# A change to a kernel

A Trainium2 kernel in raw Bass. Each change is traced through the code before it is run; then its result is given, and at the end why.

## The inputs

From the reference program:

~~~python
D_MODEL = 1024
BATCH = 1
SEQ = 128
DEPTH = 2
DEC_BATCH = 1
DEC_SEQ = 256
PAST_LEN = 128
GRID_W = 64
N_EVEN = (DEPTH + 1) // 2
N_ODD = DEPTH // 2
EPS = 1e-6
Q_BLOCK = 128
ROPE_THETA = 10000.0
SSD_HEADS = 16
SSD_HEADDIM = 64
SSD_INNER = SSD_HEADS * SSD_HEADDIM
SSD_GROUPS = 2
SSD_STATE = 64
SSD_CONV = 3
SSD_CHUNK = 128
SSD_CONV_DIM = SSD_INNER + 2 * SSD_GROUPS * SSD_STATE
MLA_HEADS = 8
MLA_Q_LORA = 256
MLA_KV_LORA = 128
MLA_NOPE = 64
MLA_ROPE = 32
MLA_V = 64
MLA_QK = MLA_NOPE + MLA_ROPE
EVEN_SPLITS = (SSD_INNER,
               SSD_INNER + SSD_CONV_DIM,
               SSD_INNER + SSD_CONV_DIM + SSD_HEADS,
               SSD_INNER + SSD_CONV_DIM + SSD_HEADS + MLA_Q_LORA)
E_IN = EVEN_SPLITS[-1] + MLA_KV_LORA + MLA_ROPE
E_OUT = SSD_INNER + MLA_HEADS * MLA_V
GQA_HEADS = 16
GQA_KV_HEADS = 4
GQA_HEAD_DIM = 64
ODD_SPLITS = (GQA_HEADS * GQA_HEAD_DIM, (GQA_HEADS + GQA_KV_HEADS) * GQA_HEAD_DIM)
O_OUT = GQA_HEADS * GQA_HEAD_DIM
TOP_K = 2
~~~

The reference program's inputs, by name, type and shape:

~~~text
x_prompt: float32 [1, 128, 1024]
x_sample: float32 [1, 256, 1024]
c: float32 [1, 1024]
state_ssd_fwd: float32 [1, 1, 16, 64, 64]
state_ssd_bwd: float32 [1, 1, 16, 64, 64]
cache_mla_ckv: float32 [1, 1, 128, 128]
cache_mla_kpe: float32 [1, 1, 128, 32]
cache_gqa_k: float32 [1, 1, 128, 4, 64]
cache_gqa_v: float32 [1, 1, 128, 4, 64]
c_ctx: float32 [1024]
g_mix: float32 [2, 1024]
g_ffn: float32 [2, 1024]
w_ada: float32 [2, 1024, 6144]
b_ada: float32 [2, 6144]
w_router: float32 [1024, 16]
router_bias: float32 [16]
w_exp_gate: float32 [2, 16, 1024, 256]
w_exp_up: float32 [2, 16, 1024, 256]
w_exp_down: float32 [2, 16, 256, 1024]
w_in_even: float32 [1, 1024, 2736]
ssd_conv_w: float32 [1, 3, 1280]
ssd_conv_b: float32 [1, 1280]
ssd_a_log_fwd: float32 [1, 16]
ssd_a_log_bwd: float32 [1, 16]
ssd_dt_bias_fwd: float32 [1, 16]
ssd_dt_bias_bwd: float32 [1, 16]
ssd_d: float32 [1, 16]
ssd_norm: float32 [1, 1024]
mla_q_a_norm: float32 [1, 256]
mla_w_q_b: float32 [1, 256, 768]
mla_kv_a_norm: float32 [1, 128]
mla_w_kv_b: float32 [1, 128, 1024]
mla_q_norm: float32 [1, 96]
mla_k_norm: float32 [1, 96]
w_out_even: float32 [1, 1536, 1024]
w_in_odd: float32 [1, 1024, 1536]
gqa_q_norm: float32 [1, 64]
gqa_k_norm: float32 [1, 64]
w_out_odd: float32 [1, 1024, 1024]
~~~

## The kernel

This version passes the check below. Parts that the changes do not touch are left out, as marked.

~~~python
import math
from contextlib import ExitStack
import numpy as np
import concourse.bass as bass
from concourse import mybir
P = 128
D = 1024
DC = D // P
T = 384
NT = T // P
DEPTH = 2
EPS = 1e-6
HS, PS, NS = 16, 64, 64
HG = HS // 2
HM, NOPE, ROPE, VM = 8, 64, 32, 64
QM = NOPE + ROPE
HQ, HKV, HD = 16, 4, 64
# ... lines 18 to 20 left out
CONV_C = 10
SLOT = 3072
RING = 8
N_ADA, N_INE, N_OUTE, N_MOE, N_INO, N_OUTO = 16, 7, 4, 32, 4, 3
# ... lines 25 to 47 left out
def build(nc, small_d, x_d, w_d, y_d, stf_d, stb_d, ckv_d, kpe_d, gk_d, gv_d):
# ... lines 49 to 51 left out
    AX = mybir.AxisListType
    MUL, ADD, SUB, MAX, MIN, EQ = ALU.mult, ALU.add, ALU.subtract, ALU.max, ALU.min, ALU.is_equal
    ctx = ExitStack()
    with ctx:
        sb = lambda name, n: ctx.enter_context(nc.sbuf_tensor(name, [P, n], f32))
        sem = lambda name: ctx.enter_context(nc.semaphore(name))
# ... lines 58 to 62 left out
        U_SIZE = 15110
        U = sb("U", U_SIZE)
        ps = ctx.enter_context(nc.psum_tensor("ps", [P, 8, 512], f32))
# ... lines 66 to 69 left out
        ident, ones = sm("ident"), sm("ones")
        tri = [sm("tri_f"), sm("tri_b")]
        mask = [sm("mask_f"), sm("mask_b")]
        def region(base, *widths):
            out, at = [], base
            for w in widths:
                out.append(U[:, at:at + w])
                at += w
            assert at <= U_SIZE, at
            return out
        mod = [misc[:, 0:96], misc[:, 96:192]]
        condS = misc[:, 192:208]
        AB = misc[:, 208:240]
        ssd_r = misc[:, 240:241]
# ... lines 84 to 89 stand in the diff
        oTy3 = oTy.rearrange("p (c t) -> p c t", c=8)
        oTm3 = oTm.rearrange("p (c t) -> p c t", c=4)
        latT = lat.rearrange("p (c t) -> p c t", c=3)
# ... lines 93 to 96 left out
        dec = [oTm[:, 0:512], oTm[:, 512:1024]]
        xw = ytok = oTm[:, 0:1024]
        ytmp = oTm[:, 1024:1536]
# ... lines 100 to 122 stand in the diff
        xgT3 = xgT.rearrange("p (b n) -> p b n", b=NT)
        yacc3 = yacc.rearrange("p (b n) -> p b n", b=NT)
        rt48 = [rt[:, 48 * i:48 * i + 48] for i in range(12)]
# ... lines 126 to 135 left out
        names = """in_small in_x cond_ready ada_done mod_ready sq_ready ss_used r_ready h_ready ab_ready slot_used job_done
            free_act free_dve chain_dve chain_act xr_ready xr_used xc_raw xc_ready z_ready lat_copied
            dk_copied e_in e_mid dt_ready cum_copied e_cum
# ... lines 139 to 145 stand in the diff
        slot_full = [sem(f"slot_full{i}") for i in range(RING)]
        steps = "au_done sil_ready act_ready tr_done trc_ready dn_done acc_ready".split()
        MAIN = {n: sem(n) for n in steps}
        OVER = {n: sem("over_" + n) for n in steps}
        outs = {n: sem("stored_" + n) for n in ("y", "stf", "stb", "ckv", "kpe", "gk", "gv")}
        jobs = []
        def job(name, by):
# ... lines 153 to 168 stand in the diff
                job(("dk",), "D")
                for c in range(CONV_C):
# ... lines 171 to 226 left out
        index = {n: i for i, (n, _) in enumerate(jobs)}
        assert len(index) == len(jobs)
        emptied, _cnt = [], {"A": 0, "D": 0}
        for n, by in jobs:
            _cnt[by] += 1
# ... lines 232 to 237 stand in the diff
        TILE = [slice(P * t, P * t + P) for t in range(NT)]
        SEG = [slice(0, P), slice(P, T)]
        block = ctx.enter_context(nc.Block())
        @block.sync
        def _(sp):
            def load(n, at, wait):
                if wait is not None:
                    sp.wait_ge(S["slot_used"], wait)
# ... lines 246 to 253 left out
            sp.wait_ge(S["x_new"], 4 * DC)
            sp.dma_start(y_d, xT[:, :, :]).then_inc(outs["y"], 16)
            for n in outs:
                sp.wait_ge(outs[n], 16)
        @block.tensor
        def _(pe):
            at = [0]
            def fill(*name):
                j = at[0]
                assert jobs[j][0] == name, (jobs[j], name)
                if j >= RB:
                    by, n = emptied[j - RB]
                    pe.wait_ge(free_of[by], n)
                at[0] += 1
                return bank(j)
            def filled(ins):
                ins.then_inc(S["job_done"], 1)
            def slot(n):
                pe.wait_ge(slot_full[n % RING], 16 * (n // RING + 1))
                return ring[:, n % RING, :]
            def used(ins):
# ... lines 275 to 293 stand in the diff
                for k in range(DC):
                    ins = mm(b[:, 0:T], ones, hT[:, k, :], start=(k == 0), stop=(k == DC - 1))
                filled(ins)
            def project(name, out, lhs, rhs, n=DC):
# ... lines 298 to 347 stand in the diff
                        b = fill("out", l, sum(cols[:j]) + m)
                        ins = project("out", b[:, 0:T], lambda k: w[:, k, P * m:P * m + P], src, n_k)
                        filled(ins)
                    pe.drain().then_inc(S["slot_used"], 1)
            def moe(l):
# ... lines 353 to 372 left out
                for by in "AD":
                    pe.wait_ge(free_of[by], max([n for o, n in emptied[:at[0]] if o == by]))
# ... lines 375 to 377 left out
                with pe.Fori(0, NG) as g:
# ... lines 379 to 434 left out
                    for e in range(GS):
# ... lines 436 to 440 left out
                        if e:
                            down(e - 1, MAIN, (e - 1) % 2, 2, 4, GS, e - 1)
                            pe.drain().then_inc(S["slot_used"], 2)
# ... lines 444 to 455 left out
                    pe.drain().then_inc(S["slot_used"], 2)
# ... lines 457 to 473 left out
            for s in range(N_INE):
                w = slot(S_INE + s).rearrange("p (k n) -> p k n", k=DC)
                for m in range(3):
                    c = 3 * s + m
                    if c < 13:
                        b = fill("xbc", c) if c < CONV_C else fill("lat", c - CONV_C)
                        filled(project("in", b[:, 0:T], lambda k: w[:, k, P * m:P * m + P], lambda k: hT[:, k, :]))
                if s >= 4:
                    lo = P if s == 4 else 0
                    for t in range(NT):
# ... lines 484 to 490 stand in the diff
                ins = mm(b[:, 48 * d:48 * d + 48], tri[d], e96[3][:, 48 * d:48 * d + 48], start=True, stop=True)
            filled(ins)
            b = fill("tot")
            filled(mm(b[:, 0:96], ones, e96[3], start=True, stop=True))
            pe.wait_ge(S["xc_ready"], CONV_C)
            nfull = 0
            for i, (t, full) in enumerate(STEPS):
# ... lines 498 to 505 left out
                if full:
# ... lines 507 to 509 left out
                    base = 8 * nfull
# ... lines 511 to 517 left out
                    def diag(u):
                        q, d = u // 2, u % 2
                        pe.wait_ge(S["s_ready"], base + u + 1)
# ... lines 521 to 526 left out
                    cums(0)
                    for u in range(8):
# ... lines 529 to 537 stand in the diff
                            if d == 0:
                                pe.wait_ge(S["st_done"], 1 if t == 1 else 2)
# ... lines 540 to 549 left out
                for d in STATES[i]:
                    pe.wait_ge(S["xw_ready"], sum(len(x) for x in STATES[:i]) + STATES[i].index(d) + 1)
                    b = fill("st", i, d)
# ... lines 553 to 561 stand in the diff
                ins = mm(b[:, 0:T], ones, lsq[:, T * k:T * k + T], start=(k == 0), stop=(k == 1))
            filled(ins)
            b = fill("sl", 1)
# ... lines 565 to 578 left out
            for s in range(4):
                src = latT[:, 2, TILE[s]] if s < NT else sm("ckv_cache")
# ... lines 581 to 584 left out
                for hh in range(2):
                    b = fill("kT", s, hh)
                    for h in range(4):
                        ins = pe.transpose(b[0:QM, P * h:P * h + P], mkt[:, QM * (4 * hh + h):QM * (4 * hh + h) + QM], ident)
# ... lines 589 to 595 stand in the diff
            pe.wait_ge(S["h_ready"], 3)
            for s in range(N_INO):
# ... lines 598 to 601 left out
                pe.drain().then_inc(S["slot_used"], 1)
# ... lines 603 to 616 left out
            for c in range(4):
                ins = pe.transpose(b[:, P * c:P * c + P], gkt[:, P * c:P * c + P], ident)
            filled(ins)
            pe.wait_ge(S["qkT_ready"], 2 * (NT + 4) + 3 * NT + 1)
# ... lines 621 to 627 stand in the diff
        def _(act):
            n_chain, n_taken = [0], [0]
            mine = [j for j, (_, by) in enumerate(jobs) if by == "A"]
            def link(ins):
                n_chain[0] += 1
                ins.then_inc(S["chain_act"], 1)
                act.wait_ge(S["chain_act"], n_chain[0])
            def take(*name):
                j = mine[n_taken[0]]
                assert jobs[j][0] == name, (jobs[j], name)
                act.wait_ge(S["job_done"], j + 1)
                n_taken[0] += 1
                return bank(j)
            def emptied_by(ins):
                ins.then_inc(S["free_act"], 1)
            def after(name):
                act.wait_ge(S["job_done"], index[name] + 1)
            A = act.activation
# ... lines 646 to 651 left out
            A(condS, sm("cond"), ACT.Silu).then_inc(S["cond_ready"], 1)
            def norm(l, i):
                if l == 0 and i == 0:
                    act.wait_ge(S["in_x"], 16)
                else:
                    act.wait_ge(S["x_new"], DC * (2 * l + i))
                A(hT, xT[:, :, :], ACT.Square).then_inc(S["sq_ready"], 1)
                b = take("ss", l, i)
                link(A(rn, b[:, 0:T], ACT.Ln, bias=EPS, scale=1.0 / D))
# ... lines 661 to 689 stand in the diff
            def moe(l):
                norm(l, 1)
                b = take("rt", l)
                A(rt48[0], b[:, 0:48], ACT.Exp, scale=-1.0).then_inc(S["rt_exp"], 1)
                act.wait_ge(S["rt_exp"], l + 1)
                act.sem_inc(S["free_act"], 1)
                for n in ("gk", "gv") if l else ():
                    act.wait_ge(outs[n], 16)
# ... lines 698 to 701 left out
                with act.Fori(0, NG) as g:
                    def count(per_group, n):
                        return g * per_group + (per_group * NG * l + n)
                    def gather(b):
                        act.wait_ge(S["xg_done"], count(NT, b + 1))
                        act.copy(S_sb[:, T * b:T * b + T], ps[:, 3, 0:T])
                        act.copy(xg, ps[:, 4:6, :].rearrange("p a n -> p (a n)")).then_inc(S["xg_copied"], 1)
                        act.wait_ge(S["xgT_done"], count(NT, b + 1))
                        act.copy(xgT3[:, b, 512:1024], ps[:, 3, :]).then_inc(S["xgT_by_act"], 1)
                    def silu(M, at_, bank_, per, n):
                        act.wait_ge(M["au_done"], count(per, n + 1))
                        A(sil_of[at_], ps[:, bank_, 0:256], ACT.Silu).then_inc(M["sil_ready"], 1)
                    def turned_act(M, at_, bank_t, per, n):
                        act.wait_ge(M["tr_done"], count(per, n + 1))
                        act.copy(actT_of[at_], ps[:, bank_t, 0:256]).then_inc(M["trc_ready"], 1)
# ... lines 717 to 725 left out
                    for e in range(GS):
# ... lines 727 to 729 left out
                        for b in (1, 2):
# ... lines 731 to 734 left out
                            with act.Else():
                                for k in ("sil_ready", "trc_ready"):
                                    if n:
# ... lines 738 to 743 stand in the diff
                act.wait_ge(S["xc_raw"], c + 1)
                A(xc3[:, c, :], xc3[:, c, :], ACT.Silu, bias=convb[:, c:c + 1]).then_inc(S["xc_ready"], 1)
            act.wait_ge(S["h_ready"], 1)
            for c in range(CONV_C):
# ... lines 748 to 753 left out
                act.copy(xr[c % 2][:, 130:386], b[:, P:T]).then_inc(S["xr_ready"], 1)
                act.wait_ge(S["xr_ready"], c + 1)
                act.sem_inc(S["free_act"], 1)
# ... lines 757 to 759 left out
            for i, (lo, w) in enumerate([(0, 256), (256, 384), (640, 384)]):
                for t in range(NT):
# ... lines 762 to 764 left out
                    act.sem_inc(S["free_act"], 1)
# ... lines 766 to 768 left out
            A(e96[1], e96[1], ACT.Ln, bias=1.0).then_inc(S["e_mid"], 1)
# ... lines 770 to 772 left out
            A(e96[8], e96[6], ACT.Exp).then_inc(S["e_cum"], 1)
            nfull = 0
            ssdn = sm("ssd_norm")
            for i, (t, full) in enumerate(STEPS):
# ... lines 777 to 783 left out
                act.wait_ge(S["free_act"], emptied[index[("bt", i)]][1])
                act.sem_inc(S["xtok_ready"], 1)
                if full:
                    for g in range(2):
                        b = take("g", i, g)
                        emptied_by(act.copy(Gs2[g], b[:, 0:P]))
                    act.wait_ge(S["free_act"], emptied[index[("g", i, 1)]][1])
                    act.sem_inc(S["g_ready"], 1)
# ... lines 792 to 797 stand in the diff
                    for k in range(2):
                        b = take("yT", i, k)
# ... lines 800 to 803 left out
            for k, n in ((0, 2 * P), (1, P)):
                b = take("sl", k)
                link(A(lr[k], b[:, 0:T], ACT.Ln, bias=EPS, scale=1.0 / n))
                act.sem_inc(S["free_act"], 1)
                A(lr[k], lr[k], ACT.Exp, scale=-0.5).then_inc(S["lr_ready"], 1)
            mkt3 = mkt.rearrange("p (h n) -> p h n", h=HM)
            def turn_qk(name, i, out):
                for hh in range(2):
                    b = take(name, i, hh)
                    act.copy(out(hh), b[0:QM, :].rearrange("p (h n) -> p h n", h=4)).then_inc(S["qkT_ready"], 1)
                    act.wait_ge(S["qkT_ready"], 2 * (i + (NT if name == "kT" else 0)) + hh + 1)
                    act.sem_inc(S["free_act"], 1)
            for t in range(NT):
# ... lines 817 to 819 left out
                act.wait_ge(S["free_act"], emptied[index[("q", t, 1)]][1])
# ... lines 821 to 823 left out
            for s in range(4):
                for hh in range(2):
                    b = take("kv", s, hh)
                    b3 = b[:, :].rearrange("p (h n) -> p h n", h=4)
                    act.copy(mkt3[:, 4 * hh:4 * hh + 4, 0:NOPE], b3[:, :, 0:NOPE])
                    emptied_by(act.copy(mv3[:, KSLOT[s], 256 * hh:256 * hh + 256].rearrange("p (h n) -> p h n", h=4), b3[:, :, NOPE:P]))
                act.wait_ge(S["free_act"], emptied[index[("kv", s, 1)]][1])
# ... lines 831 to 837 stand in the diff
                for t in range(NT):
                    b = take("in", s, t)
                    if s == 1 and t == 0:
                        act.wait_ge(S["xr_used"], 2)
                    act.copy(qkv3[:, t, 384 * s:384 * s + 384], b[:, 0:384]).then_inc(S["qkv_ready"], 1)
                    act.wait_ge(S["qkv_ready"], NT * (s // 2) + t + 1)
                    act.sem_inc(S["free_act"], 1)
            n_t = [2 * (NT + 4)]
            def turn_gqa(out, *name):
                b = take(*name)
                n_t[0] += 1
                act.copy(out, b[:, :].rearrange("p (h n) -> p h n", h=4)).then_inc(S["qkT_ready"], 1)
                act.wait_ge(S["qkT_ready"], n_t[0])
                act.sem_inc(S["free_act"], 1)
            for t in range(NT):
                qk_rsqrt(NT + 4 + 2 * t, gss[:, 0:HQ], HD, HD ** -0.5)
                for k in range(2):
                    turn_gqa(gqT3[:, 4 * k:4 * k + 4, TILE[t]], "gqT", t, k)
# ... lines 856 to 862 stand in the diff
            n_chain, n_taken = [0], [0]
            mine = [j for j, (_, by) in enumerate(jobs) if by == "D"]
            def link(ins):
                n_chain[0] += 1
                ins.then_inc(S["chain_dve"], 1)
                dve.wait_ge(S["chain_dve"], n_chain[0])
            def take(*name):
                j = mine[n_taken[0]]
                assert jobs[j][0] == name, (jobs[j], name)
                dve.wait_ge(S["job_done"], j + 1)
                n_taken[0] += 1
                return bank(j)
            def emptied_by(ins):
                ins.then_inc(S["free_dve"], 1)
            def after(*name):
                dve.wait_ge(S["job_done"], index[name] + 1)
            tt, ts, stt = dve.tensor_tensor, dve.tensor_scalar, dve.scalar_tensor_tensor
            def spread(ap, n):
                return ap.unsqueeze(2).broadcast_to([ap.shape[0], ap.shape[1], n])
            def over(ap, n):
                return ap.unsqueeze(1).broadcast_to([ap.shape[0], n, ap.shape[1]])
            def cut(ap, n):
                return ap.rearrange("p (h n) -> p h n", h=n)
# ... lines 886 to 892 stand in the diff
                g = sm("g_ffn" if i else "g_mix")[:, DC * l:DC * l + DC]
                sc = mod[l][:, 16 * (3 * i + 1):16 * (3 * i + 2)]
                sh = mod[l][:, 16 * 3 * i:16 * (3 * i + 1)]
# ... lines 896 to 905 left out
            def residual(l, part, name):
                gt = mod[l][:, 16 * part:16 * part + 16]
                for c in range(DC):
# ... lines 909 to 911 left out
                    ins.then_inc(S["x_new"], 1)
                    dve.wait_ge(S["x_new"], DC * (2 * l + (part == 5)) + c + 1)
                    dve.sem_inc(S["free_dve"], 1)
# ... lines 915 to 925 left out
            def qk_norm(n_step, x, nh, n, gain, ss, tmp, cos, sin, rope_at):
                link(tt(tmp, x, x, MUL))
                dve.tensor_reduce(ss, tmp, AX.X, ADD).then_inc(S["qk_sq"], 1)
                dve.wait_ge(S["qk_r"], n_step + 1)
                link(tt(x, x, spread(ss, n), MUL))
# ... lines 931 to 963 stand in the diff
                cut3 = lambda ap: ap.rearrange("p (t n) -> p t n", t=NT)
                link(ts(s, rt48[0], 1.0, None, ADD))
                link(dve.reciprocal(s, s))
# ... lines 967 to 1002 left out
                dve.sem_inc(S["free_dve"], 1)
                dve.sem_inc(S["flags_ready"], 1)
            def moe(l):
                norm(l, 1)
                for n in ("gk", "gv") if l else ("ckv", "kpe"):
                    dve.wait_ge(outs[n], 16)
# ... lines 1009 to 1013 left out
                with dve.Fori(0, NG) as g:
                    def count(per_group, n):
                        return g * per_group + (per_group * NG * l + n)
                    def gather(b):
# ... lines 1018 to 1021 left out
                        dve.tensor_copy(gslot[:, GS * b:GS * b + GS], ps[:, 6, 0:GS]).then_inc(S["gslot_ready"], 1)
                        dve.wait_ge(S["xgT_done"], count(NT, b + 1))
                        dve.tensor_copy(xgT3[:, b, 0:512], ps[:, 2, :]).then_inc(S["xgT_by_dve"], 1)
                    def product(e, b, M, at_, bank_, per, n):
                        dve.wait_ge(M["sil_ready"], count(per, n + 1))
                        stt(act_of[at_], ps[:, bank_, 256:512], gslot[:, GS * b + e:GS * b + e + 1],
                            sil_of[at_], MUL, MUL).then_inc(M["act_ready"], 1)
# ... lines 1029 to 1080 left out
                dve.sem_inc(S["x_new"], DC)
# ... lines 1082 to 1091 left out
            dve.wait_ge(S["free_dve"], 1)
            dve.sem_inc(S["dk_copied"], 1)
            cw = sm("conv_w")
            for c in range(CONV_C):
# ... lines 1096 to 1099 left out
                stt(o, r[:, 2:387], cw[:, 2 * CONV_C + c:2 * CONV_C + c + 1], o, MUL, ADD).then_inc(S["xc_raw"], 1)
# ... lines 1101 to 1116 left out
            dve.wait_ge(S["free_dve"], emptied[index[("cum",)]][1])
# ... lines 1118 to 1120 left out
            dve.wait_ge(S["free_dve"], emptied[index[("tot",)]][1])
# ... lines 1122 to 1125 left out
            for i, (t, full) in enumerate(STEPS):
                dve.wait_ge(S["xtok_ready"], i + 1)
                col = lambda d: slice(48 * d + HS * t, 48 * d + HS * t + HS)
                if full:
                    base = 8 * nfull
                    for d in range(2):
                        link(tt(cut(xdt[d], HS), cut(xtok, HS), spread(e96[2][:, col(d)], PS), MUL))
                    def segment(u):
                        q, d = u // 2, u % 2
                        b = take("bc", i, u)
                        if u >= 2:
                            dve.wait_ge(S["diag_done"], base + u - 1)
# ... lines 1138 to 1141 left out
                        dve.wait_ge(S["seg_ready"], base + u + 1)
                        dve.sem_inc(S["free_dve"], 1)
                    def scores(u):
                        q, d = u // 2, u % 2
                        dve.wait_ge(S["dec_ready"], base + u + 1)
                        if u == 0:
                            dve.wait_ge(S["g_ready"], nfull + 1)
                        tt(cut(dec[d], 4), cut(dec[d], 4), over(Gs2[q // 2], 4), MUL).then_inc(S["s_ready"], 1)
# ... lines 1150 to 1154 left out
                    dve.wait_ge(S["diag_done"], base + 8)
                    link(tt(cut(ytok, HS), cut(xtok, HS), spread(sm("d_skip"), PS), MUL))
                    link(tt(ytok, ytok, ps[:, 5:7, :].rearrange("p a n -> p (a n)"), ADD))
                    if t:
                        for d in range(2):
                            for g in range(2):
                                b = take("off", i, d, g)
                                link(tt(cut(ytmp, 8), cut(b[:, 0:512], 8), spread(e96[5][:, 48 * d + HS * t + 8 * g:48 * d + HS * t + 8 * g + 8], PS), MUL))
                                dve.sem_inc(S["free_dve"], 1)
                                link(tt(ytok[:, 512 * g:512 * g + 512], ytok[:, 512 * g:512 * g + 512], ytmp, ADD))
                    dve.wait_ge(S["z_ready"], 3 * NT)
                    tt(ytok, ytok, zs3[:, t, :], MUL).then_inc(S["ysq_ready"], 1)
                    dve.wait_ge(S["ynorm_ready"], nfull + 1)
                    ts(ytok, ytok, ssd_r[:, 0:1], None, MUL).then_inc(S["ynormed"], 1)
                    after("yT", i, 1)
                    nfull += 1
                for d in STATES[i]:
# ... lines 1172 to 1184 left out
                    dve.sem_inc(S["free_dve"], 1)
                    dve.sem_inc(S["st_done"], 1)
                dve.sem_inc(S["xtok_used"], 1)
            tt(lsq, lat, lat, MUL).then_inc(S["lsq_ready"], 1)
# ... lines 1189 to 1195 left out
            for k in range(NT + 4):
                s = k - NT
                dve.wait_ge(S["qt_copied"], k + 1)
                if s >= 0:
                    kpe = dk3[:, s, HS:48] if s < NT else sm("kpe_cache")
                    link(dve.tensor_copy(mkt3[:, :, NOPE:QM], over(kpe, HM)))
                t = k if s < 0 else s
                on = t in (1, 2)
# ... lines 1204 to 1210 stand in the diff
            norm(1, 0)
            for n in ("ckv", "kpe", "stf", "stb"):
                dve.wait_ge(outs[n], 16)
# ... lines 1214 to 1218 left out
            dve.wait_ge(S["free_dve"], emptied[index[("in", 2, NT - 1)]][1])
# ... lines 1220 to 1231 left out
                    step += 1
            after("gkT", NT - 1)
# ... lines 1234 to 1240 stand in the diff
        def _(pool):
            pool.wait_ge(S["dk_copied"], 1)
            pool.dma_start(kpe_d, dk3[:, 0, HS:48]).then_inc(outs["kpe"], 16)
            pool.wait_ge(S["st_done"], 4)
            pool.dma_start(stf_d, h0[0]).then_inc(outs["stf"], 16)
            pool.dma_start(stb_d, h0[1]).then_inc(outs["stb"], 16)
            pool.wait_ge(S["latn_ready"], 1)
            pool.dma_start(ckv_d, latT[:, 2, 0:P]).then_inc(outs["ckv"], 16)
            pool.wait_ge(S["qk_ready"], NT + 4 + 2)
            pool.dma_start(gk_d, qkv3[:, 0, 1024:1280]).then_inc(outs["gk"], 16)
            pool.dma_start(gv_d, qkv3[:, 0, 1280:1536]).then_inc(outs["gv"], 16)
# ... lines 1252 to 1268 left out
        for kind, parts in (("cos_", cos), ("sin_", sin)):
# ... lines 1270 to 1289 left out
    c.update(g_mix=_chunks(a["g_mix"]), g_ffn=_chunks(a["g_ffn"]), b_ada=_chunks(a["b_ada"]),
             conv_w=_chunks(a["ssd_conv_w"]), conv_b=_chunks(a["ssd_conv_b"]), ssd_norm=_chunks(a["ssd_norm"]),
             q_a_norm=_chunks(a["mla_q_a_norm"]), kv_a_norm=_chunks(a["mla_kv_a_norm"]),
             cond=np.stack([a["c_ctx"].reshape(DC, P), a["c"].reshape(DC, P)], axis=-1).transpose(1, 0, 2).reshape(P, 2 * DC),
             q_norm=_rows(a["mla_q_norm"]), k_norm=_rows(a["mla_k_norm"]), gq_norm=_rows(a["gqa_q_norm"]), gk_norm=_rows(a["gqa_k_norm"]),
             router_bias=_rows(a["router_bias"]),
# ... lines 1296 to 1320 left out
    ins = [nc.dram_tensor(n, v.shape, mybir.dt.from_np(v.dtype), kind="ExternalInput").ap() for n, v in arrays.items()]
# ... lines 1322 to 1331 left out
~~~

## The check

Each version is built for the chip and then run in the instruction-level simulator with its race detector on. The run must end, and the outputs must be finite and agree with the reference within bounds. A version can fail by a data race, a semaphore race, a deadlock, NaN or inf, wrong values, a read of memory that it has not written, or a refusal by the build. The simulator fills memory that was never written with NaN and refuses most reads of bytes that still belong to an earlier tile.

## Change 1, to the kernel above

~~~diff
--- before.py
+++ after.py
@@ -84,6 +84,7 @@
         zs, xc, oTy, oTm, lat, dk, e_sm = region(0, 3072, CONV_C * 385, 3072, 1536, 1152, 144, 1000)
         TAIL = 3072 + CONV_C * 385 + 3072 + 1536 + 1152 + 144 + 1000
         rn, = region(TAIL, 384)
+        mod_row = [U[0:2, TAIL + 896:TAIL + 1280], U[0:2, TAIL:TAIL + 384]]
         xr = [region(TAIL + 387 * i, 387)[0] for i in range(2)]
         zs3 = zs.rearrange("p (t n) -> p t n", t=NT)
         xc3 = xc.rearrange("p (c t) -> p c t", c=CONV_C)
@@ -100,23 +101,23 @@
         s_b1, Gs, Btok = region(TAIL, 512, 256, 128)
         h0 = [sm("h0")[:, 0:512], sm("h0")[:, 512:1024]]
         Gs2 = [Gs[:, 0:128], Gs[:, 128:256]]
-        mkT, mv, mPb = region(0, HM * 512, 4 * HM * VM, 768)
+        mkT, mv = region(0, HM * 512, 4 * HM * VM)
         mkT3 = mkT.rearrange("p (h n) -> p h n", h=HM)
         mv3 = mv.rearrange("p (s n) -> p s n", s=4)
         mqT3 = hTt[:, :].rearrange("p (h n) -> p h n", h=HM)
         msq = e_sm[:, 0:768]
-        mnm, mrs = e_sm[:, 768:816], e_sm[:, 816:864]
-        mkt, mot = region(TAIL, HM * QM, HM * VM)
-        mss = e_sm[:, 864:872]
+        mss = e_sm[:, 768:776]
+        mkt, = region(TAIL, HM * QM)
+        m_att = region(3072 + CONV_C * 385 + 3072 + 1536, 4 * 384, 2 * 896, 24, 24)
         lsq = hTt[:, 0:1152]
         lr = [mkT[:, 0:384], mkT[:, 384:768]]
-        qkv, gkT, gPb, gPTb, oT, gkt, gsq, got, odd_sm = region(
-            0, NT * 1536, HKV * 512, 768, 768, 3072, 512, 1024, 1024, 200)
+        qkv, gkT, oT, gkt, gsq, gP, gPT, gnm, grs, gss = region(
+            0, NT * 1536, HKV * 512, 3072, 512, 1024, 4 * 384, 2 * 896, 48, 48, 16)
+        g_att = [gP, gPT, gnm, grs]
         qkv3 = qkv.rearrange("p (t n) -> p t n", t=NT)
         gkT3 = gkT.rearrange("p (h n) -> p h n", h=HKV)
         gqT3 = hTt[:, :].rearrange("p (h n) -> p h n", h=8)
         oT3 = oT.rearrange("p (c t) -> p c t", c=8)
-        gnm, grs, gss = odd_sm[:, 0:48], odd_sm[:, 48:96], odd_sm[:, 96:112]
         htok, xg, xgT, S_sb, sel, yacc, sil, act_b, actT, rt = region(
             0, NT * D, D, NT * D, NT * T, NT * P, NT * D, 512, 512, 512, 1100)
         htok3 = htok.rearrange("p (t n) -> p t n", t=NT)
@@ -139,7 +140,7 @@
             xtok_ready xtok_used xdt_ready g_ready seg_ready dec_ready s_ready diag_done xw_ready st_done
             ytok_ready ysq_ready ynorm_ready ynormed yT_ready ssd_done lsq_ready lr_ready latn_ready
             qt_copied qk_sq qk_r qk_ready kt_nope qkT_ready
-            max_ready p_ready pt_ready pv_done o_tok o_ready x_new
+            max_ready e_ready p_ready pt_ready pv_done o_ready x_new row_done row_copied
             qkv_ready rt_exp gates_ready flags_ready
             sel_ready xg_done xg_copied gslot_ready xgT_done xgT_by_act xgT_by_dve ysum_ready sc_done sc_used gcur_ready""".split()
         S = {n: sem(n) for n in names}
@@ -153,16 +154,14 @@
             jobs.append((name, by))
         STEPS = [(2, False), (1, True), (2, True), (0, True)]
         STATES = [(1,), (0,), (), (0, 1)]
+        AHEAD = 3
         def attention_jobs(kind, heads):
-            units = [(t, h) for t in range(NT) for h in range(heads)]
-            job((kind, "s", 0), "A")
-            for u in range(len(units)):
-                if u + 1 < len(units):
-                    job((kind, "s", u + 1), "A")
-                job((kind, "pT", u), "D")
-                if units[u][1] == heads - 1:
-                    for k in range(heads // 8):
-                        job((kind, "oT", units[u][0], k), "A")
+            n = NT * heads
+            for u in range(n + AHEAD):
+                if u < n:
+                    job((kind, "s", u), "A")
+                if u >= AHEAD:
+                    job((kind, "pT", u - AHEAD), "A")
         for l in range(DEPTH):
             job(("ss", l, 0), "A")
             if l == 0:
@@ -232,6 +231,7 @@
             emptied.append((by, _cnt[by]))
         free_of = {"A": S["free_act"], "D": S["free_dve"]}
         bank = lambda j: ps[:, j % RB, :]
+        ADA_AT = {(i, u): n for n, (i, u) in enumerate([(i, u) for i in (1, 2, 3) for u in (0, 1, 3, 5, 6, 7)][:N_ADA])}
         KSLOT = [0, 2, 3, 1]
         KEYS = [(0, 128), (128, 384), (128, 384)]
         XC0 = [0, 129, 257]
@@ -275,19 +275,32 @@
                 ins.then_inc(S["slot_used"], 1)
             mm = pe.matmul
             def ada(l, j):
+                n = N_ADA * l + j
                 if j == 0:
                     pe.wait_ge(S["cond_ready"], 1)
                     if l:
                         pe.wait_ge(S["mod_ready"], l)
                 w = slot((S_ADA1 if l else S_ADA0) + j).rearrange("p (k n) -> p k n", k=DC)
+                row = ps[0:2, 7 if l else 6 + j % 2, 0:384]
+                if l and j:
+                    turn_row(l, j - 1)
+                elif j >= 2:
+                    pe.wait_ge(S["row_copied"], n - 1)
+                for k in range(DC):
+                    ins = mm(row, condS[:, 2 * k:2 * k + 2], w[:, k, :], start=(k == 0), stop=(k == DC - 1))
+                ins.then_inc(S["row_done"], 1)
+                pe.drain().then_inc(S["slot_used"], 1)
+                if not l and j:
+                    turn_row(l, j - 1)
+                if j == N_ADA - 1:
+                    turn_row(l, j)
+                    pe.drain().then_inc(S["ada_done"], 1)
+            def turn_row(l, j):
+                n = N_ADA * l + j
+                pe.wait_ge(S["row_copied"], n + 1)
                 for m in range(3):
-                    c = 2 * (3 * j + m)
-                    for k in range(DC):
-                        ins = mm(ps[:, 7, c:c + 2], w[:, k, P * m:P * m + P], condS[:, 2 * k:2 * k + 2],
-                                 start=(k == 0), stop=(k == DC - 1))
-                used(ins)
-                if j == N_ADA - 1:
-                    pe.drain().then_inc(S["ada_done"], 1)
+                    c = 384 + 2 * (3 * j + m)
+                    pe.transpose(ps[:, 7, c:c + 2], mod_row[0 if l else j % 2][:, P * m:P * m + P], ident[0:2, 0:2])
             def sum_squares(l, i):
                 pe.wait_ge(S["sq_ready"], 2 * l + i + 1)
                 b = fill("ss", l, i)
@@ -298,50 +311,40 @@
                 for k in range(n):
                     ins = mm(out, lhs(k), rhs(k), start=(k == 0), stop=(k == n - 1))
                 return ins
-            def attention(kind, heads, q_of, k_of, v_of, Pb, PTb, ot):
+            def attention(kind, heads, q_of, k_of, v_of, places):
+                Pb, PTb = places[:2]
                 base = 0 if kind == "mla" else NT * HM
-                tb = 0 if kind == "mla" else NT
-                units = [(t, h) for t in range(NT) for h in range(heads)]
-                def scores(u):
-                    t, h = units[u]
-                    k0, nk = KEYS[t]
-                    b = fill(kind, "s", u)
-                    filled(mm(b[:, 0:nk], q_of(t, h), k_of(h, k0, nk), start=True, stop=True))
-                def turn_p(u):
-                    t, h = units[u]
-                    nk = KEYS[t][1]
-                    pe.wait_ge(S["p_ready"], base + u + 1)
-                    b = fill(kind, "pT", u)
-                    for k in range(nk // P):
-                        ins = pe.transpose(b[:, P * k:P * k + P], Pb[:, 384 * (u % 2) + P * k:384 * (u % 2) + P * k + P], ident)
-                    filled(ins)
-                def values(u):
-                    t, h = units[u]
-                    k0, nk = KEYS[t]
-                    if h == 0 and t:
-                        pe.wait_ge(S["o_tok"], tb + t)
-                    pe.wait_ge(S["pt_ready"], base + u + 1)
-                    for k in range(nk // P):
-                        ins = mm(ps[:, 5 + h // 8, 64 * (h % 8):64 * (h % 8) + 64],
-                                 PTb[:, 384 * (u % 2) + P * k:384 * (u % 2) + P * k + P], v_of(k0 // P + k, h),
-                                 start=(k == 0), stop=(k == nk // P - 1))
-                    ins.then_inc(S["pv_done"], 1)
-                scores(0)
-                for u in range(len(units)):
-                    if u + 1 < len(units):
-                        scores(u + 1)
-                    turn_p(u)
-                    values(u)
-                    t, h = units[u]
-                    if h == heads - 1:
-                        pe.wait_ge(S["o_tok"], tb + t + 1)
-                        for k in range(heads // 8):
-                            b = fill(kind, "oT", t, k)
-                            for c in range(4):
-                                ins = pe.transpose(b[:, P * c:P * c + P], ot[:, 512 * k + P * c:512 * k + P * c + P], ident)
-                            filled(ins)
+                pairs = 0 if kind == "mla" else HM // 2
+                for u in range(NT * heads + AHEAD):
+                    if u < NT * heads:
+                        h, t = u // NT, u % NT
+                        k0, nk = KEYS[t]
+                        b = fill(kind, "s", u)
+                        filled(mm(b[:, 0:nk], q_of(t, h), k_of(h, k0, nk), start=True, stop=True))
+                    v = u - AHEAD
+                    if v >= 0:
+                        h, t = v // NT, v % NT
+                        pe.wait_ge(S["p_ready"], base + v + 1)
+                        b = fill(kind, "pT", v)
+                        for k in range(KEYS[t][1] // P):
+                            ins = pe.transpose(b[:, P * k:P * k + P], Pb[:, 384 * (v % 4) + P * k:384 * (v % 4) + P * k + P], ident)
+                        filled(ins)
+                        if t == 0 and h:
+                            values(kind, h - 1, base, pairs, v_of, PTb)
+                values(kind, heads - 1, base, pairs, v_of, PTb)
+            def values(kind, h, base, pairs, v_of, PTb):
+                pe.wait_ge(S["pt_ready"], base + NT * (h + 1))
+                pair = pairs + h // 2
+                if h % 2 == 0 and pair >= pairs + 2:
+                    pe.wait_ge(S["o_ready"], pair - 1)
+                r = slice(64 * (h % 2), 64 * (h % 2) + 64)
+                pt = PTb[:, 896 * (h % 2):896 * (h % 2) + 896]
+                mm(ps[r, 5 + pair % 2, 0:P], v_of(0, h), pt[:, 0:P], start=True, stop=True)
+                for k in range(NT):
+                    ins = mm(ps[r, 5 + pair % 2, P:T], v_of(1 + k, h), pt[:, P + 256 * k:P + 256 * k + 256], start=(k == 0), stop=(k == NT - 1))
+                ins.then_inc(S["pv_done"], 1)
             def project_out(l, n_k, cols, first, src):
-                pe.wait_ge(S["o_ready"], NT * (l + 1))
+                pe.wait_ge(S["o_ready"], HM // 2 + (HQ // 2 if l else 0))
                 for j, n in enumerate(cols):
                     w = slot(first + j)[:, 0:n_k * P * n].rearrange("p (k n) -> p k n", k=n_k)
                     for m in range(n):
@@ -484,7 +487,6 @@
                         b = fill("z", s - 4, t)
                         filled(project("z", b[:, 0:T - lo], lambda k: hT[:, k, TILE[t]], lambda k: w[:, k, lo:T]))
                 pe.drain().then_inc(S["slot_used"], 1)
-            ada_at = [0]
             pe.wait_ge(S["dt_ready"], 1)
             b = fill("cum")
             for d in range(2):
@@ -529,9 +531,8 @@
                         if u + 1 < 8:
                             cums(u + 1)
                         diag(u)
-                        if u % 8 in (0, 1, 3, 5, 6, 7) and ada_at[0] < N_ADA:
-                            ada(1, ada_at[0])
-                            ada_at[0] += 1
+                        if (i, u) in ADA_AT:
+                            ada(1, ADA_AT[i, u])
                     if t:
                         for d in range(2):
                             s_in = {(0, 1): h0[0], (0, 2): h0[0], (1, 2): h0[1], (1, 1): s_b1}[d, t]
@@ -553,9 +554,6 @@
                     for g in range(2):
                         ins = mm(b[64 * g:64 * g + 64, 0:512], Btok[:, 64 * g:64 * g + 64], xw[:, 512 * g:512 * g + 512], start=True, stop=True)
                     filled(ins)
-            while ada_at[0] < N_ADA:
-                ada(1, ada_at[0])
-                ada_at[0] += 1
             pe.wait_ge(S["lsq_ready"], 1)
             b = fill("sl", 0)
             for k in range(2):
@@ -589,7 +587,7 @@
                     filled(ins)
             pe.wait_ge(S["qkT_ready"], 2 * (NT + 4))
             attention("mla", HM, lambda t, h: mqT3[0:QM, h, TILE[t]], lambda h, k0, nk: mkT3[0:QM, h, k0:k0 + nk],
-                      lambda s, h: mv3[:, s, 64 * h:64 * h + 64], mPb, msq, mot)
+                      lambda s, h: mv3[:, s, 64 * h:64 * h + 64], m_att)
             project_out(0, 12, (2, 2, 2, 2), S_OUTE, lambda k: oTy3[:, k, :] if k < 8 else oTm3[:, k - 8, :])
             moe(0)
             sum_squares(1, 0)
@@ -621,7 +619,7 @@
             attention("gqa", HQ, lambda t, h: gqT3[64 * (h % 2):64 * (h % 2) + 64, h // 2, TILE[t]],
                       lambda h, k0, nk: gkT3[64 * (h % 2):64 * (h % 2) + 64, h // 4, k0:k0 + nk],
                       lambda s, h: (sm("v_cache")[:, 64 * (h // 4):64 * (h // 4) + 64] if s == 1 else
-                                    qkv3[:, {0: 0, 2: 1, 3: 2}[s], 1280 + 64 * (h // 4):1280 + 64 * (h // 4) + 64]), gPb, gPTb, got)
+                                    qkv3[:, {0: 0, 2: 1, 3: 2}[s], 1280 + 64 * (h // 4):1280 + 64 * (h // 4) + 64]), g_att)
             project_out(1, 8, (3, 3, 2), S_OUTO, lambda k: oT3[:, k, :])
             moe(1)
         @block.scalar
@@ -661,29 +659,36 @@
                 A(rn, rn, ACT.Exp, scale=-0.5).then_inc(S["r_ready"], 1)
                 act.wait_ge(S["r_ready"], 2 * l + i + 1)
                 act.sem_inc(S["free_act"], 1)
-            def attention(kind, heads, Pb, nm, rs, oT_of):
+            def attention(kind, heads, places):
+                Pb, PTb, nm, rs = places
                 base = 0 if kind == "mla" else NT * HM
-                units = [(t, h) for t in range(NT) for h in range(heads)]
-                for u, (t, h) in enumerate(units):
-                    b = take(kind, "s", u)
-                    act.wait_ge(S["max_ready"], base + u + 1)
-                    if u >= 2:
-                        after((kind, "pT", u - 2))
-                    nk = KEYS[t][1]
-                    A(Pb[:, 384 * (u % 2):384 * (u % 2) + nk], b[:, 0:nk], ACT.Exp, bias=nm[:, u:u + 1],
-                      accum_out=rs[:, u:u + 1]).then_inc(S["p_ready"], 1)
-                    act.wait_ge(S["p_ready"], base + u + 1)
-                    act.sem_inc(S["free_act"], 1)
-                    if h == 0 and t:
-                        turned(kind, heads, t - 1, oT_of)
-                turned(kind, heads, NT - 1, oT_of)
-            def turned(kind, heads, t, oT_of):
-                for k in range(heads // 8):
-                    b = take(kind, "oT", t, k)
-                    ins = act.copy(oT_of(t, k), b[:, 0:512].rearrange("p (c t) -> p c t", c=4))
-                    emptied_by(ins)
-                act.wait_ge(S["free_act"], emptied[index[(kind, "oT", t, heads // 8 - 1)]][1])
-                act.sem_inc(S["o_ready"], 1)
+                for n in ("ckv", "kpe") if kind == "mla" else ():
+                    act.wait_ge(outs[n], 16)
+                for u in range(NT * heads + AHEAD):
+                    if u < NT * heads:
+                        b = take(kind, "s", u)
+                        act.wait_ge(S["max_ready"], base + u + 1)
+                        if u >= 4:
+                            after((kind, "pT", u - 4))
+                        nk = KEYS[u % NT][1]
+                        A(Pb[:, 384 * (u % 4):384 * (u % 4) + nk], b[:, 0:nk], ACT.Exp, bias=nm[:, u:u + 1],
+                          accum_out=rs[:, u:u + 1]).then_inc(S["e_ready"], 1)
+                        act.wait_ge(S["e_ready"], base + u + 1)
+                        act.sem_inc(S["free_act"], 1)
+                    v = u - AHEAD
+                    if v >= 0:
+                        h, t = v // NT, v % NT
+                        b = take(kind, "pT", v)
+                        if t == 0 and h >= 2:
+                            act.wait_ge(S["pv_done"], base // NT + h - 1)
+                        pt = PTb[:, 896 * (h % 2):896 * (h % 2) + 896]
+                        out, src = pt[:, 0:P], b[:, 0:P]
+                        if t:
+                            out = pt[:, P:].rearrange("p (k q) -> p k q", k=3)[:, :, P * (t - 1):P * t]
+                            src = b[:, 0:384].rearrange("p (k q) -> p k q", k=3)
+                        act.copy(out, src).then_inc(S["pt_ready"], 1)
+                        act.wait_ge(S["pt_ready"], base + v + 1)
+                        act.sem_inc(S["free_act"], 1)
             def qk_rsqrt(n_step, ss, n, scale):
                 act.wait_ge(S["qk_sq"], n_step + 1)
                 rsqrt(ss, ss, n, scale).then_inc(S["qk_r"], 1)
@@ -738,6 +743,12 @@
                                         act.wait_ge(OVER[k], count(2 * GS, n))
                                     act.sem_inc(OVER[k], 1)
                     turned_act(MAIN, (GS - 1) % 2, 2, GS, GS - 1)
+            def copy_row(l, j):
+                n = N_ADA * l + j
+                act.wait_ge(S["row_done"], n + 1)
+                act.copy(mod_row[0 if l else j % 2], ps[0:2, 7 if l else 6 + j % 2, 0:384]).then_inc(S["row_copied"], 1)
+            for j in range(N_ADA):
+                copy_row(0, j)
             norm(0, 0)
             convb = sm("conv_b")
             def conv_silu(c):
@@ -792,6 +803,10 @@
                     for u in range(8):
                         act.wait_ge(S["seg_ready"], 8 * nfull + u + 1)
                         A(dec[u % 2], dec[u % 2], ACT.Exp).then_inc(S["dec_ready"], 1)
+                        if (i, u - 1) in ADA_AT:
+                            copy_row(1, ADA_AT[i, u - 1])
+                    if (i, 7) in ADA_AT:
+                        copy_row(1, ADA_AT[i, 7])
                     act.wait_ge(S["ysq_ready"], nfull + 1)
                     link(A(zs3[:, t, :], ytok, ACT.Square, accum_out=ssd_r))
                     rsqrt(ssd_r, ssd_r, D).then_inc(S["ynorm_ready"], 1)
@@ -831,7 +846,7 @@
                 act.sem_inc(S["qt_copied"], 1)
                 qk_rsqrt(NT + s, mss, QM, 1.0)
                 turn_qk("kT", s, lambda hh: mkT3[0:QM, 4 * hh:4 * hh + 4, P * KSLOT[s]:P * KSLOT[s] + P])
-            attention("mla", HM, mPb, mnm, mrs, lambda t, k: oTm3[:, :, TILE[t]])
+            attention("mla", HM, m_att)
             moe(0)
             norm(1, 0)
             for s in range(1, N_INO, 2):
@@ -856,7 +871,7 @@
                 qk_rsqrt(NT + 4 + 2 * t + 1, gss[:, 0:HKV], HD, 1.0)
                 turn_gqa(gkT3[:, :, P * KSLOT[t]:P * KSLOT[t] + P], "gkT", t)
             turn_gqa(gkT3[:, :, P * KSLOT[3]:P * KSLOT[3] + P], "gkT", 3)
-            attention("gqa", HQ, gPb, gnm, grs, lambda t, k: oT3[:, 4 * k:4 * k + 4, TILE[t]])
+            attention("gqa", HQ, g_att)
             moe(1)
         @block.vector
         def _(dve):
@@ -886,7 +901,7 @@
             def modulation(l):
                 dve.wait_ge(S["ada_done"], l + 1)
                 b_ada = sm("b_ada")[:, 48 * l:48 * l + 48]
-                tt(mod[l].rearrange("p (c n) -> p c n", n=2), ps[:, 7, 0:96].rearrange("p (c n) -> p c n", n=2),
+                tt(mod[l].rearrange("p (c n) -> p c n", n=2), ps[:, 7, 384:480].rearrange("p (c n) -> p c n", n=2),
                    spread(b_ada, 2), ADD).then_inc(S["mod_ready"], 1)
                 dve.wait_ge(S["mod_ready"], l + 1)
             def norm(l, i):
@@ -931,33 +946,32 @@
                 link(tt(x, x, over(gain, nh), MUL))
                 if cos is not None:
                     rope(x[:, :, rope_at:n], cos, sin, tmp[:, :, rope_at:n], nh, n - rope_at)
-            def attention(kind, heads, nm, rs, Pb, PTb, ot):
+            def attention(kind, heads, places, out):
+                Pb, PTb, nm, rs = places
                 base = 0 if kind == "mla" else NT * HM
-                units = [(t, h) for t in range(NT) for h in range(heads)]
-                def row_max(u):
-                    after(kind, "s", u)
-                    j = index[(kind, "s", u)]
-                    dve.tensor_reduce(nm[:, u:u + 1], bank(j)[:, 0:KEYS[units[u][0]][1]], AX.X, MAX, negate=True).then_inc(S["max_ready"], 1)
-                row_max(0)
-                for u, (t, h) in enumerate(units):
-                    nk = KEYS[t][1]
-                    if u + 1 < len(units):
-                        row_max(u + 1)
-                    b = take(kind, "pT", u)
-                    if u >= 2:
-                        dve.wait_ge(S["pv_done"], base + u - 1)
-                    dve.tensor_copy(PTb[:, 384 * (u % 2):384 * (u % 2) + nk], b[:, 0:nk]).then_inc(S["pt_ready"], 1)
-                    dve.wait_ge(S["pt_ready"], base + u + 1)
-                    dve.sem_inc(S["free_dve"], 1)
-                    if h == heads - 1:
-                        r = rs[:, heads * t:heads * t + heads]
-                        dve.wait_ge(S["pv_done"], base + u + 1)
-                        link(dve.reciprocal(r, r))
-                        if t:
-                            after(kind, "oT", t - 1, heads // 8 - 1)
-                        for k in range(heads // 8):
-                            ins = tt(cut(ot[:, 512 * k:512 * k + 512], 8), cut(ps[:, 5 + k, :], 8), spread(r[:, 8 * k:8 * k + 8], 64), MUL)
-                        ins.then_inc(S["o_tok"], 1)
+                pairs = 0 if kind == "mla" else HM // 2
+                for n in ("ckv", "kpe") if kind == "mla" else ():
+                    dve.wait_ge(outs[n], 16)
+                n_u = NT * heads
+                for u in range(n_u + 1):
+                    if u < n_u:
+                        after(kind, "s", u)
+                        dve.tensor_reduce(nm[:, u:u + 1], bank(index[(kind, "s", u)])[:, 0:KEYS[u % NT][1]], AX.X, MAX, negate=True).then_inc(S["max_ready"], 1)
+                    v = u - 1
+                    if v >= 0:
+                        nk = KEYS[v % NT][1]
+                        dve.wait_ge(S["e_ready"], base + v + 1)
+                        link(dve.reciprocal(rs[:, v:v + 1], rs[:, v:v + 1]))
+                        p = Pb[:, 384 * (v % 4):384 * (v % 4) + nk]
+                        ts(p, p, rs[:, v:v + 1], None, MUL).then_inc(S["p_ready"], 1)
+                    w = v - 8
+                    if w >= 0 and w % 6 == 0:
+                        pair_out(w // 6, pairs, base, out)
+                for k in range((n_u - 1 - 8) // 6 + 1, heads // 2):
+                    pair_out(k, pairs, base, out)
+            def pair_out(k, pairs, base, out):
+                dve.wait_ge(S["pv_done"], base // NT + 2 * k + 2)
+                dve.tensor_copy(out[:, k, :], ps[:, 5 + (pairs + k) % 2, 0:T]).then_inc(S["o_ready"], 1)
             def gates_of(l):
                 fw = sm("first_wins")
                 s, sel, msel, key, oh1, ms2, oh2 = rt48[1], rt48[2], rt48[3], rt48[4], rt48[5], rt48[6], rt48[7]
@@ -1204,7 +1218,7 @@
                 qk_norm(k, mkt3, HM, QM, sm("q_norm" if s < 0 else "k_norm"), mss, msq3,
                         rot("cos_e", t, ROPE) if on else None, rot("sin_e", t, ROPE) if on else None, NOPE)
                 dve.sem_inc(S["qk_ready"], 1)
-            attention("mla", HM, mnm, mrs, mPb, msq, mot)
+            attention("mla", HM, m_att, oTm3)
             modulation(1)
             residual(0, 2, "out")
             moe(0)
@@ -1234,7 +1248,7 @@
             for i in range(2):
                 link(dve.tensor_copy(cut(gkt, HKV)[:, :, 64 * i:64 * i + 64], cut(sm("k_cache"), HKV)))
             dve.sem_inc(S["qk_ready"], 1)
-            attention("gqa", HQ, gnm, grs, gPb, gPTb, got)
+            attention("gqa", HQ, g_att, oT3)
             residual(1, 2, "out")
             moe(1)
         @block.gpsimd
~~~

### Trace

1. The diff in order.
   - `mod_row`: two 2-partition rows, at TAIL+896 and TAIL.
   - Regions: `m_att` over lat/dk/e_sm/TAIL, `mkt` alone at TAIL, new GQA buffers.
   - Semaphores: `e_ready`, `row_done`, `row_copied` added, `o_tok` removed.
   - Jobs: "s" and "pT" only, pT three units behind, both emptied by ACT.
   - PE `ada`: builds a [2,384] row in PSUM, ACT copies it, and PE turns it into bank 7 columns 384 to 479. `ADA_AT` fixes the places for layer 1.
   - PE attention: head-major, output directly transposed in banks 5 and 6. `project_out` waits for 4, then 12.
   - ACT: exp, PT copy, `copy_row`. DVE: max, normalising, `pair_out`, and `modulation` at the new columns.

2. Space. TAIL = 3072+3850+3072+1536+1152+144+1000 = 13826. `mod_row[0]` is 14722:15106, inside 15110, and starts just after `Btok` (13826+896 = 14722). `mod_row[1]` is 13826:14210, shared with `rn` and `xr`. `m_att` starts at 11530: Pb to 13066, PTb to 14858, nm to 14882, rs to 14906. The GQA region sums to 4608+2048+3072+512+1024+1536+1792+48+48+16 = 14704. All fit.

3. Does `m_att` overwrite live data? Pb covers `lat`, `dk` and the start of `msq`; PTb covers the rest of `msq` and `mkt`. PE issues the first score after `qkT_ready` reaches 14, behind its latent projections and transposes. ACT and DVE wait for both `outs["ckv"]` and `outs["kpe"]`. The stores and readers are finished before the first exp.

4. Score ring and lag. u=0: s 0, max, exp, `e_ready` 1, reciprocal, scale, `p_ready` 1. u=3: s 3, then pT 0 waits for `p_ready` 1. u=4: ACT writes Pb slot 0 after job pT 0, which PE issued in trip 3. The last trips, u=24 to 26 for MLA, issue only pT 21 to 23. The job list has the same order on PE and ACT. No cycle appears.

5. Can PT be overwritten while values read it? Head 2 reuses half 0 at v=6, and ACT waits `pv_done` base//3+1, that is head 0. PE issues values for head 0 at v=3. Layout: t=0 uses 0:128; t=1 and t=2 fill 128-wide halves of each 256 block from 128, which matches `pt[:, P+256*k:...]`. Closed.

6. Output banks. Pair 0 uses bank 5, pair 1 bank 6, and pair 2 waits `o_ready` 1. DVE copies pair k after `pv_done` 2k+2. Pair 0 is copied when v=8, at loop u=9; PE needs s 9 and pT 6 for head 1, and max 9 has just been issued. For GQA, pair 6 waits `o_ready` 5, which is four from MLA plus one. Final counts 4 and 12 match `project_out`. Both halves of a pair come from PE in order, with start flags that precede each group. Closed.

7. Layer 1 modulation. `ADA_AT` has six entries for i=1, six for i=2 and u=0,1,3,5 for i=3, sixteen in all. For j≥1 `turn_row` waits for the previous copy before PE writes bank 7 again, and the row matmul follows on the same engine. Then PE leaves bank 7 alone until ACT has copied. At (3,5), the last `turn_row` waits for `copy_row(1,15)`, which ACT reaches after dec 6. `cums(6)` was issued before that ada call, and segment 6 needs diag 4 only. No hang.

8. Layer 0 modulation, first trips. j=0: row in bank 6, `row_done` 1. j=1: row = `ps[0:2, 7, 0:384]`, `ins.then_inc(S["row_done"], 1)` gives 2, then drain, then `turn_row(0, 0)`. That call waits only `row_copied` ≥ 1, which is the copy of row 0 from bank 6. It then writes `ps[:, 7, 384:386]`, `386:388` and `388:390` on all 128 partitions.

9. What does ACT do at that point? `copy_row(0, 1)` waits `row_done` ≥ 2 and reads `ps[0:2, 7, 0:384]`. Both operations become free after the j=1 matmul, and neither waits for the other. The columns are disjoint, but the bank is 7 and both touch partitions 0 and 1 of quadrant 0. The Trainium skill's PSUM page states that TensorE writing while ScalarE reads one bank and quadrant collides even at disjoint columns, and must be ordered by a semaphore.

10. Does another wait close it? For j=2 the row lies in bank 6 and `turn_row(0,1)` waits `row_copied` 2, so this trip is clean. j=3 puts the row in bank 7 again, and `turn_row(0,2)` waits only for 3 while copy 3 reads bank 7. This repeats for every odd j up to 15. At j=15, `turn_row(0,14)` waits 15 and meets copy 15; only the final `turn_row(0,15)` waits 16. `pe.wait_ge(S["row_copied"], n - 1)` stands before the row matmul and asks for older copies. The drain orders PE with itself and not with ACT. A 384-element ACT copy is long beside the short PE drain, so overlap is likely.

11. SBUF reuse of rows: copy 2 overwrites `mod_row[0]` after `row_done` 3, which PE signals after the transposes of row 0. `rn` is written after the "ss" job. The place of `sum_squares(0, 0)` relative to layer 0's ada calls is in left-out lines, so no verdict rests on it. `modulation(0)` reads 384:480 after `ada_done`, and `ada(1,0)` waits `mod_ready`. Operand shapes [2,128] with `ident[0:2,0:2]` give [128,2], which is legal.

12. Weighing: attention counts, buffers and layer 1 rows close. The open place is layer 0, odd j: PE transposes into bank 7 beside ACT's read of bank 7, ordered by nothing. The forecast is a PSUM bank conflict early in the run; the remaining doubt is whether the detector compares whole banks or only bytes.

Verdict before the run: it fails with a data race (chance of passing: 30 in 100).

### Result

The version failed with a data race.

~~~text
PsumBankConflict: PSUM bank conflict (core 0): Activation READ(ps) and the earlier PE WRITE(ps) both use PSUM bank 7, partitions 0-31, and nothing orders them: the earlier instruction is PE instruction #19 and engine Activation is only synchronized with PE instructions through #16.
Prior Instruction I-185 :  PE Matmult out=[dt.float32@ps_set+3972:[[4096, 128], [1, 2]]] in=[dt.float32@small_set:[[6679, 2], [1, 2]], dt.float32@U_set+14978:[[15110, 2], [1, 128]]] start_tensor_calc=True stop_tensor_calc=True is_transpose=True tile_size=(32, 128) tile_position=(0, 0) 
Current Instruction I-3742 : ACT TensorCopy wait:S[row_done]>=2 out=[dt.float32@U_set+13826:[[15110, 2], [1, 384]]] in=[dt.float32@ps_set+3584:[[4096, 2], [1, 384]]]  update:S[row_copied]++1
~~~

## Trying a fix

Steps 8 to 10 found it: ACT's `row_done` >= 2 copy reads bank 7 beside PE #19, the third transpose of `turn_row(0, 0)`; only #16, the row matmul, is ordered. Rows in banks 5 and 6 leave bank 7 to the transposes and keep the overlap.

~~~diff
--- before.py
+++ after.py
@@ -282,5 +282,5 @@
                         pe.wait_ge(S["mod_ready"], l)
                 w = slot((S_ADA1 if l else S_ADA0) + j).rearrange("p (k n) -> p k n", k=DC)
-                row = ps[0:2, 7 if l else 6 + j % 2, 0:384]
+                row = ps[0:2, 7 if l else 5 + j % 2, 0:384]
                 if l and j:
                     turn_row(l, j - 1)
@@ -747,5 +747,5 @@
                 n = N_ADA * l + j
                 act.wait_ge(S["row_done"], n + 1)
-                act.copy(mod_row[0 if l else j % 2], ps[0:2, 7 if l else 6 + j % 2, 0:384]).then_inc(S["row_copied"], 1)
+                act.copy(mod_row[0 if l else j % 2], ps[0:2, 7 if l else 5 + j % 2, 0:384]).then_inc(S["row_copied"], 1)
             for j in range(N_ADA):
                 copy_row(0, j)
~~~

Layer 0 rows now alternate between banks 5 and 6. Before row j reuses a bank, `row_copied` >= n - 1 covers copy j - 2, and ACT never reads bank 7 in that phase. Layer 1 already waits before its transposes. Bank 5 is likely idle that early, since its printed uses come later, and the last `turn_row` waits for all 16 copies. The remaining risk is a later fault in the new attention that this early stop hid. Chance of passing: 80 in 100.

The patched version passed the check.

The run confirms that rows in banks 5 and 6 cure the fault in layer 0, and no conflict hidden behind it showed; the patched version was not run on a chip. It adds no wait and keeps the overlap of the transposes with the next row's copy. That bank 5 is idle so early rested partly on left-out lines, which the forecast marks as likely; the pass agrees with it.

## Why change 1 failed

The deciding rule, stated by the Trainium skill's PSUM page, is that two engines on one bank and quadrant must be ordered, even at disjoint columns. Before the change only PE wrote bank 7 in `ada`, and DVE read it after `ada_done`; ACT had no part in it. On a chip, accesses that overlap in time can raise `PSUM_COLLISION`, and colliding reads mostly return wrong data.

The trace in hindsight. The forecast was right, and steps 8 and 9 decided it. Step 10 correctly extends the fault to every odd j and to no even one; its claim that overlap is likely is an estimate of durations.

One detail is false. Step 4 says the last trips "issue only pT 21 to 23"; at u=24, v=21 gives t=0 and h=7, so PE also issues the values of head 6. This changes nothing in the verdict.

Step 12's doubt, whole banks or only bytes, is settled: the message compares bank and partitions. Step 11 left the place of `sum_squares(0, 0)` open; the patched version's pass shows no fault there.

To carry over. When a change stages rows in PSUM banks by parity and another engine copies them out, list for each parity which bank the next write on PE touches and which copy its wait covers. Compare whole bank and quadrant rather than columns.
